# A change to a kernel

A Trainium2 kernel in raw Bass. Each change is traced through the code before it is run; then its result is given, and at the end why.

## The inputs

From the reference program:

~~~python
D_MODEL = 1024
BATCH = 1
SEQ = 512
DEPTH = 1
GRID_W = 64
CTX_LEN = 256
D_MIX = D_MODEL
GLA_WIDTH = D_MIX // 2
POOL_WIDTH = D_MIX - GLA_WIDTH
GLA_HEADS = 4
GLA_DV = GLA_WIDTH // GLA_HEADS
GLA_DK = GLA_DV // 2
GLA_QK = GLA_HEADS * GLA_DK
GATE_RANK = 16
GATE_NORMALIZER = 16.0
GLA_CHUNK = 64
POOL_GROUPS = 4
POOL_GC = POOL_WIDTH // POOL_GROUPS
POOL_WINDOWS = (2, 4, 8, 16)
N_EXPERTS = 32
TOP_K = 4
D_FF = D_MODEL
SWIGLU_LIMIT = 7.0
SWIGLU_ALPHA = 1.702
EXPERT_BLOCK = 128
N_MOD = 6
EPS = 1e-6
D_IN = 2 * GLA_QK + 2 * GLA_WIDTH + 2 * GATE_RANK + POOL_WIDTH
SPLIT_POINTS = (GLA_QK, 2 * GLA_QK, 2 * GLA_QK + GLA_WIDTH, 2 * GLA_QK + 2 * GLA_WIDTH,
                2 * GLA_QK + 2 * GLA_WIDTH + GATE_RANK, 2 * GLA_QK + 2 * GLA_WIDTH + 2 * GATE_RANK)
DEPTH_2 = 2
PLE_DIM = 256
ROPE_THETA = 10000.0
NORM_EPS = 1e-6
Q_BLOCK = 128
RET_WIDTH = D_MODEL // 2
RET_HEADS = 8
RET_HEAD_DIM = RET_WIDTH // RET_HEADS
RET_CHUNK = 128
S5_GROUP = 16
S5_STATE = 64
def setup_inputs(seed=0):
    out = dict(first_inputs(seed))
    for name, value in second_inputs(seed + 1).items():
        if name != "x":
            out[name + "_2"] = value
    return out
def setup_inputs(seed=0):
    import zlib
    import numpy as np
    out = dict(_drawn_inputs(seed))
    spreads = {}
    factors = {'gla_norm_w': 4.098, 'b_gu': 5.493, 'b_down': 6.488, 'diff_lambda_q1_2': 6.033}
    for name, (base, spread) in spreads.items():
        noise = np.random.default_rng([zlib.crc32(name.encode()), seed]).standard_normal(out[name].shape)
        drawn = base * np.exp(spread * noise) if base else spread * noise
        out[name] = __import__('jax').numpy.asarray(drawn.astype(out[name].dtype))
    for name, factor in factors.items():
        out[name] = (out[name] * factor).astype(out[name].dtype)
    return out
~~~

## The kernel

This version passes the check below. Parts that the changes do not touch are left out, as marked.

~~~python
import numpy as np
import concourse.bass as bass
from concourse import mybir
F32 = mybir.dt.float32
F32R = mybir.dt.float32r
BF16 = mybir.dt.bfloat16
I32 = mybir.dt.int32
U32 = mybir.dt.uint32
ALU = mybir.AluOpType
ACT = mybir.ActivationFunctionType
AX = mybir.AxisListType
EPS = 1e-6
NRING = 18
SLOT = 1024
NUNIT = 4
UNIT = 1024
ARENA = 24064
# ... lines 18 to 20 left out
def const_tables():
# ... lines 22 to 31 left out
    out["iota"] = np.tile(np.arange(128, dtype=f), (128, 1))
    out["tok"] = (p[:, None] + 128 * np.arange(4)[None, :]).astype(f)
    out["pmod"] = np.tile((p % 32).astype(f)[:, None], (1, 4))
# ... lines 35 to 67 left out
        lo = w // 2
# ... lines 69 to 101 left out
class Side:
    def __init__(self, e, sem, at, frees):
        self.e, self.sem, self.at, self.frees = e, sem, at, frees
        self.n, self.seen, self.jobs, self.slow = 0, {}, [], []
        self.u, self.limit, self.squares, self.loop, self.pair = 0, None, 2, None, False
    def wait_ge(self, sem, value):
        if value > self.seen.get(sem, 0):
            self.seen[sem] = value
            if self.loop is None:
                self.e.wait_ge(sem, value)
            else:
                j, per, after = self.loop
                self.e.wait_ge(sem, j * per.get(sem, 0) + value)
                self.e.sem_inc(after, 1)
# ... lines 116 to 119 left out
    def inc(self, ins, key=None):
# ... lines 121 to 124 left out
    def note(self, key):
        self.at[key if isinstance(key, tuple) else (key,)] = self.n
    def own(self):
        self.wait_ge(self.sem, self.n)
    def free(self, name):
        if not self.at.known:
            self.frees.setdefault(name, []).append((self.sem, self.n))
# ... lines 132 to 137 left out
    def step(self):
        if not self.advance(self.jobs) or self.pair:
            self.advance(self.slow)
    def finish_jobs(self):
        while self.jobs:
            self.step()
    def finish_all(self):
        while self.jobs or self.slow:
            self.step()
class Vector(Side):
    def tt(self, o, x, y, op, key=None):
        self.own()
        self.inc(self.e.tensor_tensor(o, x, y, op), key)
    def ts(self, o, x, s1, s2, op0, op1, key=None):
        self.own()
        if op1 is None:
            self.inc(self.e.tensor_scalar(o, x, s1, None, op0), key)
        else:
            self.inc(self.e.tensor_scalar(o, x, s1, s2, op0, op1), key)
    def stt(self, o, x, s, y, op0, op1, key=None):
        self.own()
        self.inc(self.e.scalar_tensor_tensor(out=o, in0=x, scalar=s, in1=y, op0=op0, op1=op1), key)
    def copy(self, o, x, key=None):
        self.own()
        self.inc(self.e.tensor_copy(o, x), key)
    def recip(self, o, x, key=None):
        self.own()
        self.inc(self.e.reciprocal(o, x), key)
    def reduce(self, o, x, op, key=None):
        self.own()
        self.inc(self.e.tensor_reduce(o, x, AX.X, op), key)
    def scan(self, o, x, y, key=None):
        self.own()
        self.inc(self.e.tensor_tensor_scan(o, x, y, 0.0, ALU.mult, ALU.add), key)
    def fill(self, o, x, key=None):
# ... lines 173 to 175 left out
    def act(self, o, x, f, key=None, bias=None, scale=None, accum=None):
        kw = {}
        if bias is not None:
            kw["bias"] = bias
        if scale is not None:
            kw["scale"] = scale
        if accum is not None:
            kw["accum_out"] = accum
        self.own()
        self.inc(self.e.activation(o, x, f, **kw), key)
    def copy(self, o, x, key=None):
        self.act(o, x, ACT.Copy, key)
class Tensor(Side):
    def __init__(self, e, sem, at, frees, banks, ident):
        Side.__init__(self, e, sem, at, frees)
        self.banks, self.ident = banks, ident
        self.turn, self.inuse, self.cur, self.prev = 0, [], {}, {}
    def turns(self, sem, at, loop):
        x = Tensor(self.e, sem, at, self.frees, self.banks, self.ident)
        x.loop = loop
        return x
    def bank(self, name, held=(), at=None):
        b = at
        while b is None:
            b = self.turn % 8
            self.turn += 1
            if b in held or b in self.inuse:
                b = None
        self.banks[name] = b
        self.prev[name] = self.cur.get(b)
        self.cur[b] = name
        return b
    def claim(self, name):
        for sem, value in self.frees.get(self.prev[name], ()):
            self.wait_ge(sem, value)
    def mm(self, o, l_, r_, start, stop, key=None, count=False):
        ins = self.e.matmul(o, l_, r_, start=start, stop=stop, skip_group_check=True)
        if count or key is not None:
            self.inc(ins, key)
    def mm3(self, o, l_, x, start, stop, key=None, count=False):
        (lh, ll), (rh, rl) = l_, x
# ... lines 217 to 222 stand in the diff
        if count or key is not None:
            self.inc(ins, key)
class Piece:
    def __init__(self, i, src, kt, n, split, slot):
        self.i, self.src, self.kt, self.n, self.split = i, src, kt, n, split
# ... lines 228 to 230 left out
        self.before = slot[3]
# ... lines 232 to 234 left out
        self.i, self.w, self.k0, self.kt, self.n = i, piece, k0, kt, piece.n
class Stream:
    def __init__(self, tag, slots):
        self.tag, self.slots = tag, list(slots)
        self.pieces, self.units, self.raws = [], [], []
    def plan(self, src, kt, n, split=True):
# ... lines 241 to 255 left out
def build(nc, ins, out):
    TOFF, _ = table_offsets()
    I = ins
    def sb(name, shape, dt=F32):
        return nc.alloc_sbuf_tensor(name, shape, dt)
    H = sb("H", [128, 8 * 512])
    KC = sb("KC", [128, 256])
    COLS = sb("COLS", [128, 160])
    MOD = sb("MOD", [128, 96])
    SM = sb("SM", [128, 256])
    BPT = sb("BPT", [128, 1536])
    base = (nc.sbuf_base + 31) // 32 * 32
    ar = nc.alloc_sbuf_tensor_at("arena", [128, ARENA], F32, offset=base)
    arr = nc.alloc_sbuf_tensor_at("arena_r", [128, ARENA], F32R, offset=base)
# ... lines 270 to 273 left out
    PB = [PS[:, i * 512:(i + 1) * 512] for i in range(8)]
    hm_d = nc.dram_tensor("hm_scratch", (512, 1024), F32).ap()
    y_d = nc.dram_tensor("y_scratch", (NBLK * 128, 1024), F32).ap()
    ident = KC[:, 0:128]
    ones = KC[:, 128:256]
# ... lines 279 to 283 left out
    s_hm = [sem("s_hm0"), sem("s_hm1")]
# ... lines 285 to 292 left out
    def pe(*key):
        return s_pe, at_pe[key]
    def dve(*key):
        return s_dve, at_dve[key]
    def act(*key):
        return s_act, at_act[key]
    def pool(*key):
        return s_pool, at_pool[key]
    def loaded(name):
        return s_ld.get(name), n_ld.get(name, 0)
    def load(q, name, dst, src, first=True):
        if name not in s_ld:
            s_ld[name] = sem("s_ld_" + name)
        if not at_pe.known:
            n_ld[name] = n_ld.get(name, 0) + 16
        q.e.dma_start(dst, src).then_inc(s_ld[name], 16)
    def a(lo, n, shape=None):
        v = ar[:, lo:lo + n]
        return v if shape is None else v.rearrange("p (a b) -> p a b", b=shape)
    def r(lo, n, shape=None):
        v = arr[:, lo:lo + n]
        return v if shape is None else v.rearrange("p (a b) -> p a b", b=shape)
# ... lines 315 to 320 left out
    def bank_of(name):
        return PB[banks[name]] if name in banks else PB[0]
    LOOPS = {}
    def all_wait(q, key):
        q.note(("all", key))
        barrier_of(q, key)
    def barrier_of(q, key):
        for table, s_ in ((at_pe, s_pe), (at_dve, s_dve), (at_act, s_act)):
            q.wait_ge(s_, table["all", key])
    def land(q, w):
        q.wait_ge(w.sem, w.landed)
    def fetch(s, st, i):
        w = st.pieces[i]
        if w.before is not None:
            if w.before[0] == "gathered":
                barrier_of(s, "moe")
                s.wait_ge(s_g[0], 16)
            elif w.before[0] == "all":
                barrier_of(s, w.before[1])
            elif w.before[0] == "pool":
                s.wait_ge(*pool(w.before[1]))
            else:
                s.wait_ge(*st.pe(*w.before))
        dst = place(w.base, w.kt * w.n).rearrange("p (a b) -> p a b", b=w.n)
        s.e.dma_start(dst, w.src()).then_inc(w.sem, 16)
    def unit_tiles(u):
        m, o, lo = u.kt * u.n, (u.i % NUNIT) * UNIT, u.w.base + u.k0 * u.n
        return WU[:, o:o + m], place(lo, m), place(lo, m, True)
    def conv_hi(q, st, i):
        if i < len(st.units) and (q.limit is None or i < q.limit):
            u = st.units[i]
            h, raw, _ = unit_tiles(u)
            land(q, u.w)
            if i >= NUNIT:
                q.wait_ge(*st.used(i - NUNIT))
            q.inc(q.e.activation(h, raw, ACT.Copy), (st.tag, "hi", i))
    def conv_lo(q, st, i):
        if i < len(st.units) and (q.limit is None or i < q.limit):
            u = st.units[i]
            h, raw, lo = unit_tiles(u)
            land(q, u.w)
            q.wait_ge(*st.hi(i))
            q.inc(q.e.tensor_tensor(lo, raw, h.bitcast(F32), ALU.subtract), (st.tag, "lo", i))
    def take_unit(p, st):
        u = st.units[p.u]
        p.u += 1
        h, _, lo = unit_tiles(u)
        return u, h.rearrange("p (a b) -> p a b", b=u.n), lo.rearrange("p (a b) -> p a b", b=u.n)
    def raw_tile(w):
        return place(w.base, w.kt * w.n).rearrange("p (a b) -> p a b", b=w.n)
    def main_stream(tag, slots):
        st = Stream(tag, slots)
        st.pe = pe
        st.used = lambda i: pe(tag, "used", i)
        st.hi = lambda i: act(tag, "hi", i)
        st.lo = lambda i: dve(tag, "lo", i)
# ... lines 377 to 379 left out
    def plan_cols(st, w, kt, lo, n, split=True):
        kp = SLOT // n
        for k in range(0, kt, kp):
            g = min(kp, kt - k)
            st.plan(lambda w=w, k=k, g=g, lo=lo, n=n: wsrc(w[k * 128:(k + g) * 128, :], lo, n), g, n, split)
    w_ada, w_in = I["w_ada"][0], I["w_in"][0]
    SLOTS = [[s_ring[i], ARENA + i * SLOT, 0, None] for i in range(NRING)]
    MORE = [[s_more[i], lo, 0, ("gathered",)] for i, lo in enumerate(
        [14336 + 1024 * n for n in range(5)] + [20480 + 1024 * n for n in range(3)])]
    PARK = SLOTS[9:]
    W = main_stream("w", SLOTS[0:9])
    for c in (0, 2, 1, 3):
        plan_cols(W, w_ada, 8, c * 512, 512, False)
    for lo, n in ((0, 512), (1536, 128), (512, 512), (1024, 512), (1568, 512)):
        plan_cols(W, w_in, 8, lo, n)
    for g in range(4):
        for h in range(2):
# ... lines 397 to 413 stand in the diff
            widen()
            W.plan(lambda k=k: src(k), 1, 1024)
    def plan_gu(e, what):
        cs = slice(what * 1024, what * 1024 + 1024)
# ... lines 418 to 488 left out
    def units_of(width, kt):
        return -(-kt // (UNIT // width))
    def dense(q, conv, st, widths, kt, evac, mode="fm", ntile=4, between=None):
        for c, width in enumerate(widths):
            nt = (width // 128) if mode == "fm" else ntile
            n_u = units_of(width, kt)
            def last(c=c, nt=nt):
                for m in range(nt):
                    evac(c, m)
            dense_units(st, q.u, n_u, conv, q, last, between if c == 0 else None)
            q.u += n_u
    def dense_pe(p, st, name, widths, x_of, kt, mode="fm", ntile=4, n=512, after=None, between=None):
        for c, width in enumerate(widths):
            nt = (width // 128) if mode == "fm" else ntile
            bs = [p.bank((name, c, m)) for m in range(nt)]
            p.inuse.extend(bs)
            k0 = 0
            while k0 < kt:
                u, h, l_ = take_unit(p, st)
                last = k0 + u.kt == kt
                for m in range(nt):
                    key = (name, c, m)
                    o = PB[bs[m]]
                    if m == 0:
                        p.wait_ge(*st.lo(u.i))
                    if k0 == 0:
                        p.claim(key)
                    for k in range(u.kt):
                        kk = k0 + k
                        end = k == u.kt - 1
                        stop = last and end
                        if mode == "fm":
                            xh, xl, tok = x_of(kk)
                            if tok is not None:
                                p.wait_ge(*tok)
                            ms = slice(m * 128, (m + 1) * 128)
                            p.mm3(o[:, 0:n], (h[:, k, ms], l_[:, k, ms]), (xh, xl), kk == 0, stop,
                                  key if stop else None, end)
                        else:
                            xh, xl, tok = x_of(kk, m)
                            if tok is not None:
                                p.wait_ge(*tok)
# ... lines 531 to 537 left out
                if between is not None and c == 0:
                    between(i)
                if not last:
                    p.step()
# ... lines 542 to 547 stand in the diff
    HC = a(6400, 2048, 256)
    R1, count = [], [0, 0]
    def vec(name, src, n, half=0):
        R1.append((name, count[half], n, half, src))
# ... lines 552 to 580 left out
        for name, at, n, half, src in R1:
            load(q, "rows", rows[at:at + n, half * 128:half * 128 + 128], src)
    def load_pe(p):
        p.wait_ge(*loaded("kc"))
        p.wait_ge(*loaded("x"))
# ... lines 586 to 590 left out
        p.wait_ge(*loaded("ctx"))
# ... lines 592 to 597 left out
        p.wait_ge(*loaded("rows"))
# ... lines 599 to 617 left out
    mcol = MOD[:, :].rearrange("p (j s) -> p j s", s=2)
# ... lines 619 to 622 left out
    def M(i, k, s=0):
        return mcol[:, i * 8 + k, s:s + 1]
# ... lines 625 to 629 left out
    def sumsq_pe(p, tag, nk, T, sq, mat=None, held=()):
# ... lines 631 to 636 left out
    def root1_dve(v, tag, nk, T, r_, scale):
        v.wait_ge(*pe("sumsq", tag, nk - 1))
# ... lines 639 to 643 left out
    def root3_dve(v, tag, r_):
        v.wait_ge(*act("root", tag))
        v.recip(r_, r_, ("rms", tag))
    def ada_pe(p, c):
        key = ("ada", c)
        b = p.bank(key)
        p.inuse.append(b)
        w = None
        for k in range(8):
            if k % 2 == 0:
                w = W.raws[RAW_ADA[c] + k // 2]
                land(p, w)
            if k == 0:
                p.wait_ge(*act("silu c"))
                p.claim(key)
            p.mm(PB[b][0:2, :], cc[:, k, :], raw_tile(w)[:, k % 2, :], k == 0, k == 7, count=k % 2 == 1)
            if k % 2 == 1:
                p.note(w.done)
            if k == 3:
                yield
        p.note(("ada", c))
        p.inuse.remove(b)
        yield
        b = p.bank(("adat", c))
        p.wait_ge(*act("ada", c))
        p.claim(("adat", c))
        mr = ada_row(c)
        for j in range(4):
            p.tp(PB[b][:, 2 * j:2 * j + 2], mr[:, j * 128:(j + 1) * 128], ("adat", c) if j == 3 else None)
        yield
    def ada_act(q, c):
        yield
        q.wait_ge(*pe("ada", c))
        if c > 4:
            q.wait_ge(*pe("adat", c - 1))
        q.copy(ada_row(c), bank_of(("ada", c))[0:2, :], ("ada", c))
        q.free(("ada", c))
        yield
        yield
# ... lines 683 to 695 stand in the diff
    def mod_act(q):
        q.limit = U_IN
        q.wait_ge(*dve("all", "cols"))
# ... lines 699 to 716 left out
    def mod_pe(p):
# ... lines 718 to 720 left out
        for c in FIRST:
            part = ada_pe(p, c)
# ... lines 723 to 728 left out
        for _ in turn[0]:
# ... lines 730 to 760 left out
    MX = a(2560, 4096, 512)
# ... lines 762 to 770 left out
    def proj_pe(p):
        bs = [p.bank(("qk", m)) for m in range(6)]
        for u_ in range(4):
            u, h, l_ = take_unit(p, W)
            p.wait_ge(*W.lo(u.i))
            for m in range(4):
                ms = slice(m * 128, (m + 1) * 128)
# ... lines 778 to 795 left out
        u, h, l_ = take_unit(p, W)
        p.wait_ge(*W.lo(u.i))
        for lo, n, xh, xl in ((0, 512, HXh, HXl), (512, 256, HCh, HCl)):
# ... lines 799 to 847 left out
        for lo, n in ((0, 512), (512, 256)):
# ... lines 849 to 899 left out
    def pw(lo, n, shape=None):
# ... lines 901 to 941 left out
        for lo, dst, nm in ((0, B0, "s5_b_re_2"), (64, B0, "s5_b_im_2"), (64, BI, "s5_b_re_2"), (0, BI, "s5_b_im_2")):
            load(g, "s5b", dst[lo:lo + 64, :, :], I[nm][0].rearrange("g p c -> p g c"))
        for lo, nm in ((0, "s5_c_re_2"), (64, "s5_c_im_2")):
# ... lines 945 to 1171 left out
    BC = a(18688, 3072, 768)
# ... lines 1173 to 1189 left out
        for _ in range(4):
            yield
    def gates_dve(v):
# ... lines 1193 to 1201 left out
        for h in range(2):
# ... lines 1203 to 1205 left out
            for c4 in (2 * h, 2 * h + 1):
                src, dst = f1[:, (c4 % 2) * 768:(c4 % 2) * 768 + 768], BC[:, c4, :]
                if h:
                    src, dst = src[:, ::-1], dst[:, ::-1]
# ... lines 1210 to 1261 left out
    def decay_products(v, ci):
# ... lines 1263 to 1265 left out
        v.wait_ge(*act("e all", ci))
# ... lines 1267 to 1269 left out
    def gla_pe(p):
        for ht in range(2):
            OB = [p.bank(("o", ht, hl)) for hl in range(2)]
            p.inuse.extend(OB)
            for d in range(2):
# ... lines 1275 to 1322 left out
                for hl in range(2):
                    ps = slice(hl * 64, hl * 64 + 64)
                    for n in range(8):
                        ns = slice(n * 64, (n + 1) * 64)
                        p.mm(PB[OB[hl]][:, ns], ST[ps, n, hl * 128:(hl + 1) * 128], QBs[ci % 2][ps, ns], False,
# ... lines 1328 to 1334 stand in the diff
            sumsq_pe(p, ("head", ht, hl), 1, 512, [sqo[hl]])
        yield
        yield
# ... lines 1338 to 1341 left out
        for hl in range(2):
# ... lines 1343 to 1348 left out
        for hl in range(2):
# ... lines 1350 to 1355 left out
        for hl in range(2):
# ... lines 1357 to 1359 left out
        for hl in range(2):
# ... lines 1361 to 1366 left out
    def gla_act(q):
# ... lines 1368 to 1393 left out
        all_wait(q, "gla end")
    def gla_dve(v):
        for ht in range(2):
            for d in range(2):
# ... lines 1398 to 1405 left out
                v.wait_ge(*loaded("mask"))
# ... lines 1407 to 1418 left out
                for i, n in enumerate(ORDER[d]):
# ... lines 1420 to 1431 left out
                    if i % 4 == 3:
                        v.step()
                if ci < 3:
                    decay_products(v, ci + 1)
# ... lines 1436 to 1451 stand in the diff
            q.wait_ge(*pe("ssq", "mlp", k - q.squares))
        q.act(sqt(q, k), hk(k), ACT.Square, ("sq", "mlp", k))
        q.act(HM[:, k, :], hk(k), ACT.Copy, ("hm", k), scale=gm2[:, k:k + 1])
        yield
    def tile_pe(p, k):
        if k == 0:
            p.inuse.append(p.bank("ssq"))
            p.inuse.append(p.bank("logits"))
            yield
        b, bl = p.banks["ssq"], p.banks["logits"]
        p.wait_ge(*act("sq", "mlp", k))
        if k == 0:
            p.claim("ssq")
            p.claim("logits")
        for m in range(4):
            p.mm(PB[b][:, 2 * m:2 * m + 2], sqt(p, k)[:, m * 128:(m + 1) * 128], ones[:, 0:2], k == 0 and m == 0, k == 7,
                 ("ssq", "mlp", k) if m == 3 else None)
        p.wait_ge(*act("hm", k))
        for t in range(4):
            p.mm(PB[bl][:, t * 32:(t + 1) * 32], HM[:, k, t * 128:(t + 1) * 128], wr[:, k, :], k == 0 and t == 0, k == 7,
                 "logits" if k == 7 and t == 3 else None)
        yield
    def tile_dve(v, k):
        yield
    def shift_pe(p):
        bs = [p.bank(("shift", c)) for c in range(3)]
        p.wait_ge(*loaded("router"))
# ... lines 1479 to 1523 stand in the diff
            kk = c * 4 + m
            v.wait_ge(*pe(name, c, m))
            b = bank_of((name, c, m))[:, :]
            if gcol is None:
                v.tt(hk(kk), b, hk(kk), ALU.add, ("resid", tag, kk))
            else:
                v.stt(hk(kk), b, gcol(kk), hk(kk), ALU.mult, ALU.add, ("resid", tag, kk))
            v.free((name, c, m))
            if tag is not None:
                v.jobs.append(tile_dve(v, kk))
        return f
    def none(c, m):
# ... lines 1536 to 1546 stand in the diff
        return lambda k: (hl[0][:, k, :], hl[1][:, k, :], dve("parts", tag, k))
# ... lines 1548 to 1652 stand in the diff
    MXI = a(o + 160, 32, 8).bitcast(U32)
    IDF = a(o + 192, 32, 8)
# ... lines 1655 to 1663 left out
    T3 = a(o + 2128, 512)
    BK4 = a(o + 2640, 16)
# ... lines 1666 to 1672 stand in the diff
    IDXI = a(K0, NBLK).bitcast(I32)
    DEST = a(K0 + 48, 16).bitcast(I32)
# ... lines 1675 to 1681 left out
    def route_dve(v):
# ... lines 1683 to 1695 left out
        for name in ("tri", "iota", "tok", "pmod", "sel"):
            v.wait_ge(*loaded("t_" + name))
# ... lines 1698 to 1723 left out
        for src, tmp, res in ((BLK, T2, BK4), (OFF, T3, OF4)):
# ... lines 1725 to 1737 left out
        v.wait_ge(*pe("slots"))
# ... lines 1739 to 1744 left out
        v.ts(XE, XE, 31.0, None, ALU.min, None)
        v.ts(SELX, XE, pmod[:, 0:1], None, ALU.is_equal, None, "selb")
        v.copy(SI[:, 0:16], XE)
# ... lines 1748 to 1753 stand in the diff
        v.tt(W4, W4, SS.unsqueeze(2).to_broadcast([128, 4, 4]), ALU.mult)
    def route_act(q):
# ... lines 1756 to 1770 stand in the diff
            p.wait_ge(*dve("slots", i // 4))
            if i == 0:
                p.claim("slots")
            p.mm(PB[b][:, 0:48], LH[:, i, :], RH[:, i, :], i == 0, i == 15, "slots" if i == 15 else None)
# ... lines 1775 to 1796 left out
        p.bank(name, at=0)
        p.claim(name)
        p.bank(name, at=1)
# ... lines 1800 to 1817 left out
    def rows_pe(p, z, b, xh, xl, k, name):
        u, wh, wl = take_unit(p, z.st)
        p.wait_ge(*z.st.hi(u.i))
# ... lines 1821 to 1824 left out
        p.wait_ge(*z.st.lo(u.i))
# ... lines 1826 to 1828 left out
    def gu_pe(p, z, e, i, what, lhs, after=None):
# ... lines 1830 to 1867 left out
    def sel(e):
        x = SELB[0:96, e:e + 1] if e < 32 else SELX[0:96, 0:1]
# ... lines 1870 to 1876 stand in the diff
            def beside_gate(k):
                if e and k == 2:
# ... lines 1879 to 1931 left out
    def gather_rows(g, i, idx, s_):
        g.e.indirect_dma_start(out=XG[i], out_offset=None, in_=hm_d,
                               in_offset=bass.IndirectOffsetOnAxis(ap=idx, axis=0)).then_inc(s_, 16)
    def moe_pool(g):
        g.wait_ge(*dve("idx"))
# ... lines 1937 to 1942 stand in the diff
            gather_rows(g, e % 2, IDXI[:, e:e + 1], s_g[e % 2])
    def rows_stored(q):
# ... lines 1945 to 1955 left out
    LW.used = lambda i: (s_lp, lt_pe["l", "used", i])
    LW.hi = lambda i: (s_la, lt_act["l", "hi", i])
    LW.lo = lambda i: (s_lv, lt_dve["l", "lo", i])
# ... lines 1959 to 1984 left out
    def loop_sp(s):
        def body(x):
# ... lines 1987 to 1990 left out
            x.wait_ge(*LOOP.act("rows", "x"))
# ... lines 1992 to 2032 left out
    def loop_pe(p):
        def body(x):
            xturn_pe(x, LOOP, "x", 0, (s_lx, 16))
            x.wait_ge(*LOOP.dve("sel"))
# ... lines 2037 to 2041 left out
    def xw(lo, n, shape=None):
# ... lines 2043 to 2156 left out
        S = bank_of("ssq0")[:, 0:8].rearrange("p (t s) -> p t s", s=2)
# ... lines 2158 to 2481 left out
        for _ in range(8):
# ... lines 2483 to 2585 left out
    SS3 = a(8192, 2048, 512)
    sp = parts(10240, 4)
    mxp = (r(8192, 4096, 512), r(14336, 4096, 512))
    def s5_in_pe(p):
# ... lines 2590 to 2599 left out
        p.wait_ge(*loaded("t_jm"))
# ... lines 2601 to 2610 left out
        p.wait_ge(*loaded("s5kk"))
# ... lines 2612 to 2631 left out
    def s5_late_load(g):
        g.wait_ge(s_gsd, 16)
        g.wait_ge(s_wwd, 16)
        barrier_of(g, "ret done")
# ... lines 2636 to 2640 left out
    def s5_scan_dve(v):
        v.copy(D0, R8.unsqueeze(2).to_broadcast([128, 32, 64]))
        v.fill(D0[:, :, 0:1], 0.0)
        v.wait_ge(*loaded("s5ww"))
# ... lines 2645 to 2659 left out
    def out5(q, g0):
        name = ("y5g", g0)
        src = bank_of(name)[0:64, :].rearrange("p (g t c) -> p t g c", t=8, c=16)
# ... lines 2663 to 2678 left out
    def s5_out_pe(p):
# ... lines 2680 to 2684 left out
        p.wait_ge(*dve("xs"))
        p.wait_ge(*loaded("s5gs"))
# ... lines 2687 to 2695 left out
        for j in range(4):
            yv = PB[j][:, :].rearrange("p (n t) -> p t n", t=8)
            for s_ in range(8):
                p.mm(yv[:, s_, :], YN[:, s_, j * 128:(j + 1) * 128], ident[0:64, 0:64], False, s_ == 7,
# ... lines 2700 to 2709 stand in the diff
        dense(v, conv_lo, X, [512], 4, f)
    def mixed_act(q):
        split_act(q, "mix2", mxp, lambda k: MX2[:, k, :])
# ... lines 2713 to 2787 left out
    def embedding_pe(p, l):
        def f(i):
            if i == 3:
                p.wait_ge(*loaded(f"p{l}"))
# ... lines 2792 to 2836 left out
        dense(q, conv_hi, X, [512, 512], 8, ev_g, between=beside_act(q, f"ple{l}"))
# ... lines 2838 to 2867 left out
        dense(v, conv_lo, X, [512, 512], 8, ev_g, between=beside_dve(v, f"ple{l}"))
# ... lines 2869 to 2943 left out
        nk = (i + 1) * 128
# ... lines 2945 to 2954 left out
    def exps_dve(v, u):
        i, q, p = u % 4, u % 2, u % 3
        nk = (i + 1) * 128
# ... lines 2958 to 2963 left out
    def exps_act(q, u):
        i, b, p = u % 4, u % 2, u % 3
        nk = (i + 1) * 128
# ... lines 2967 to 2969 left out
        for s_ in range(2):
            q.act(EE[p][s_][:, 0:nk], PB[2 * b + s_][:, 0:nk], ACT.Exp, ("exp", u),
                  bias=mxc[p][:, s_:s_ + 1], scale=0.125, accum=dnc[p][:, s_:s_ + 1])
# ... lines 2973 to 2991 left out
    def turned_act(q, u):
        i, p = u % 4, u % 2
        nk = (i + 1) * 128
# ... lines 2995 to 3036 left out
    def head_dve(v, h):
# ... lines 3038 to 3046 left out
        v.wait_ge(*act("head root", h))
# ... lines 3048 to 3090 left out
    def out_tiles_pe(p):
        for t in range(4):
            for h in range(2):
                name = ("tile out", t, h)
                b = p.bank(name)
                for k in range(4):
                    p.wait_ge(*dve("resid", "fin2", 4 * h + k))
# ... lines 3098 to 3107 left out
    def out_tiles_act(q):
        root_act(q, "fin2")
        for t in range(4):
            q.wait_ge(*dve("root", "fin2"))
# ... lines 3112 to 3126 left out
    def program_pe(p):
        load_pe(p)
        all_wait(p, "cols")
        mod_pe(p)
        p.slow, p.pair = [s5_small_pe(p)], True
# ... lines 3132 to 3138 stand in the diff
        router_pe(p)
        route_pe(p)
        p.note(("all", "moe"))
        moe_pe(p)
        rows_stored(p)
        all_wait(p, "experts done")
# ... lines 3145 to 3148 left out
        all_wait(p, "ret in")
        all_wait(p, "ret qd")
        heads_pe(p)
        all_wait(p, "ret done")
# ... lines 3153 to 3155 left out
        all_wait(p, "s5 done")
        dense_pe(p, X, "glu", [512], of_parts("ss", sp), 4)
        all_wait(p, "glu done")
# ... lines 3159 to 3162 left out
        all_wait(p, "qkv done")
# ... lines 3164 to 3168 left out
    def program_act(q):
        load_act(q)
        all_wait(q, "cols")
        mod_act(q)
        q.slow, q.pair = [s5_small_act(q)], True
# ... lines 3174 to 3180 stand in the diff
        router_act(q)
        route_act(q)
        q.note(("all", "moe"))
        moe_act(q)
        rows_stored(q)
        all_wait(q, "experts done")
# ... lines 3187 to 3194 left out
        all_wait(q, "ret in")
        all_wait(q, "ret qd")
        heads_act(q)
        all_wait(q, "ret done")
# ... lines 3199 to 3201 left out
        all_wait(q, "s5 done")
        glu_act(q)
        all_wait(q, "glu done")
# ... lines 3205 to 3208 left out
        all_wait(q, "qkv done")
# ... lines 3210 to 3214 left out
    def program_dve(v):
        load_dve(v)
        all_wait(v, "cols")
        mod_dve(v)
        v.slow, v.pair = [s5_small_dve(v)], True
# ... lines 3220 to 3226 stand in the diff
        router_dve(v)
        route_dve(v)
        v.note(("all", "moe"))
        moe_dve(v)
        rows_stored(v)
        all_wait(v, "experts done")
# ... lines 3233 to 3239 left out
        all_wait(v, "ret in")
        decayed_dve(v)
        all_wait(v, "ret qd")
        heads_dve(v)
        all_wait(v, "ret done")
        s5_scan_dve(v)
        all_wait(v, "s5 done")
        glu_dve(v)
        all_wait(v, "glu done")
# ... lines 3249 to 3252 left out
        all_wait(v, "qkv done")
# ... lines 3254 to 3256 left out
        gains_dve(v)
        ple_dve(v, 1, "fin2", None)
        out_tiles_dve(v)
# ... lines 3260 to 3266 stand in the diff
        loop_pool(g)
        combine_pool(g)
        rot_load(g)
# ... lines 3270 to 3273 left out
        barrier_of(g, "qkv done")
        embedding_load(g, 1)
    def program_sp(s):
# ... lines 3277 to 3284 left out
        barrier_of(s, "experts done")
# ... lines 3286 to 3294 left out
    LOOPS.update(p=(s_lp, lt_pe), v=(s_lv, lt_dve), a=(s_la, lt_act), g=(s_lg, lt_pool), s=(None, Table()))
# ... lines 3296 to 3305 left out
    with nc.Block() as block:
        @block.tensor
        def _(eng):
            program_pe(Tensor(eng, s_pe, at_pe, frees, banks, ident))
        @block.scalar
        def _(eng):
            program_act(Scalar(eng, s_act, at_act, frees))
        @block.vector
        def _(eng):
            program_dve(Vector(eng, s_dve, at_dve, frees))
        @block.gpsimd
        def _(eng):
            program_pool(Vector(eng, s_pool, at_pool, frees))
        @block.sync
        def _(eng):
# ... lines 3321 to 3344 left out
~~~

## The check

Each version is built for the chip and then run in the instruction-level simulator with its race detector on. The run must end, and the outputs must be finite and agree with the reference within bounds. A version can fail by a data race, a semaphore race, a deadlock, NaN or inf, wrong values, a read of memory that it has not written, or a refusal by the build. The simulator fills memory that was never written with NaN and refuses most reads of bytes that still belong to an earlier tile.

## Change 1, to the kernel above

~~~diff
--- before.py
+++ after.py
@@ -217,6 +217,8 @@
         self.mm(o, lh, rh, start, False)
         self.mm(o, lh, rl, False, False)
         self.mm(o, ll, rh, False, stop, key, count)
+    def turn_more(self, o, x, start):
+        self.e.matmul(o, x, self.ident, start=start, stop=False, is_transpose=True, skip_group_check=True)
     def tp(self, o, x, key=None, count=False):
         k = x.shape[0]
         ins = self.e.transpose(o, x, self.ident[0:k, 0:k])
@@ -397,17 +399,20 @@
             W.plan(lambda g=g, h=h: I["ptab"][g, h * 256:(h + 1) * 256, :].rearrange("(j p) n -> p j n", p=128), 2, 512,
                    False)
     W.plan(lambda: I["w_pool"][0].rearrange("g c d -> c g d"), 4, 128, False)
-    for c in range(4, 12):
+    for c in range(4, 10):
         plan_cols(W, w_ada, 8, c * 512, 512, False)
     U_IN = len(W.units)
-    for c in range(2):
-        plan_cols(W, I["w_out"][0], 8, c * 512, 512)
+    plan_cols(W, w_ada, 8, 5120, 512, False)
+    plan_cols(W, I["w_out"][0], 8, 0, 512)
+    plan_cols(W, w_ada, 8, 5632, 512, False)
+    for x in PARK:
+        x[3] = ("pool", "s5 parked")
+    W.slots = PARK[0:4] + W.slots
+    plan_cols(W, I["w_out"][0], 8, 512, 512)
     N_FIRST = len(W.pieces)
     def widen():
         if len(W.pieces) == N_FIRST + 9:
-            for x in PARK:
-                x[3] = ("pool", "s5 parked")
-            W.slots = PARK + MORE + W.slots
+            W.slots = PARK[4:] + PARK[0:4] + MORE + [x for x in W.slots if x not in PARK]
     last_id = [0]
     def plan_moe(src):
         for k in range(8):
@@ -542,6 +547,35 @@
             for b in bs:
                 p.inuse.remove(b)
             p.step()
+    def by_tiles(q, c, evac):
+        for m in range(4):
+            evac(c, m)
+            q.step()
+            q.step()
+    def by_tiles_pe(p, st, name, c, x_of, kt, after):
+        units = [take_unit(p, st) for _ in range(units_of(512, kt))]
+        for m in range(4):
+            key, ms = (name, c, m), slice(m * 128, (m + 1) * 128)
+            b = p.bank(key)
+            p.inuse.append(b)
+            p.claim(key)
+            k0 = 0
+            for u, h, l_ in units:
+                p.wait_ge(*st.lo(u.i))
+                for k in range(u.kt):
+                    xh, xl, tok = x_of(k0 + k)
+                    if tok is not None:
+                        p.wait_ge(*tok)
+                    end = k0 + k == kt - 1
+                    p.mm3(PB[b], (h[:, k, ms], l_[:, k, ms]), (xh, xl), k0 + k == 0, end, key if end else None,
+                          k == u.kt - 1)
+                if m == 3:
+                    p.note((st.tag, "used", u.i))
+                k0 += u.kt
+            p.inuse.remove(b)
+            after(c, m)
+            p.step()
+            p.step()
     xt = a(256, 4096, 1024)
     ct = a(4352, 2048, 1024)
     rows = a(22784, 256)
@@ -683,13 +717,15 @@
     def ada_dve(v, c):
         yield
         yield
+        add_ada(v, c)
+        yield
+    def add_ada(v, c):
         v.wait_ge(*pe("adat", c))
         v.own()
         v.inc(v.e.tensor_tensor(
             mcol[:, 4 * c:4 * c + 4, :], bank_of(("adat", c))[:, 0:8].rearrange("p (j s) -> p j s", s=2),
             C("bada", 4 * c, 4).unsqueeze(2).to_broadcast([128, 4, 2]), ALU.add), ("ada", c))
         v.free(("adat", c))
-        yield
     RAW_ADA = [4 * FIRST.index(c) if c < 4 else 25 + 4 * (c - 4) for c in range(12)]
     def ada_row(c):
         return ar[0:2, c * 512:c * 512 + 512] if c < 4 else ar[0:2, 22272:22784]
@@ -1328,7 +1364,7 @@
                              d == 1 and n == 7, ("o", ci, hl) if n == 7 else None)
             p.jobs.append(head_norm_pe(p, ht, OB))
         p.finish_all()
-        all_wait(p, "gla end")
+        p.note(("all", "gla end"))
     def head_norm_pe(p, ht, OB):
         yield
         for hl in range(2):
@@ -1436,16 +1472,17 @@
                 v.step()
             v.jobs.append(head_norm_dve(v, ht))
         v.finish_all()
-        all_wait(v, "gla end")
+        v.note(("all", "gla end"))
     def sqt(q, k):
         return a(21504 + (k % q.squares) * 512, 512)
-    rt = SM[:, 80:88]
+    rt, rs = SM[:, 80:88], SM[:, 72:80]
     gm2 = SM[:, 64:72]
     HM = a(0, 4096, 512)
     wr = a(23040, 256, 32)
-    br, brow = ar[0:1, 23296:23328], ar[0:1, 23328:23360]
-    srow = [ar[0:1, 23360:23872], ar[0:1, 22528:23040]]
-    SROW, BROW = a(20480, 1024), a(23904, 32)
+    br, brow, BROW = ar[0:1, 23296:23328], ar[0:1, 23328:23360], a(23904, 32)
+    S3 = SM[:, 204:228].rearrange("p (k x) -> p k x", x=3)
+    R3 = SM[:, 192:204].rearrange("p (t x) -> p t x", x=3)
+    srow, rrow = arr[0:3, 20480:21504], arr[0:3, 22528:23040]
     def tile_act(q, k):
         q.wait_ge(*dve("resid", "mlp", k))
         if k >= q.squares:
@@ -1479,45 +1516,38 @@
         p.wait_ge(*dve("gm2"))
         for c in range(3):
             p.claim(("shift", c))
+        p.wait_ge(*dve("shift parts"))
         for k in range(8):
-            p.mm(PB[bs[k // 4]][0:1, (k % 4) * 128:(k % 4 + 1) * 128], M(3, k), ident, k % 4 == 0, k % 4 == 3,
+            p.mm(PB[bs[k // 4]][0:3, (k % 4) * 128:(k % 4 + 1) * 128], S3[:, k, :], ident, k % 4 == 0, k % 4 == 3,
                  ("shift", k // 4) if k % 4 == 3 else None)
         for k in range(8):
             p.mm(PB[bs[2]][0:1, 0:32], M(3, k), wr[:, k, :], k == 0, False)
         p.mm(PB[bs[2]][0:1, 0:32], ones[0:1, 0:1], br, False, True, ("shift", 2))
         yield
         yield
+        b = p.bank("shifts")
         p.wait_ge(*dve("shift rows"))
-        for c in range(3):
-            b = p.bank(("shifts", c))
-            p.claim(("shifts", c))
-            x = srow[c] if c < 2 else brow
-            p.mm(PB[b][:, 0:x.shape[1]], ones[0:1, :], x, True, True, ("shifts", c))
+        p.claim("shifts")
+        p.mm(PB[b][:, 0:32], ones[0:1, :], brow, True, True, "shifts")
         yield
         yield
     def shift_act(q):
-        yield
-        yield
-        yield
-        for c in range(2):
-            q.wait_ge(*pe("shifts", c))
-            q.copy(SROW[:, c * 512:(c + 1) * 512], bank_of(("shifts", c))[:, :], ("shifts", c))
-            q.free(("shifts", c))
-        yield
+        for _ in range(4):
+            yield
     def shift_dve(v):
         yield
         for c in range(2):
             v.wait_ge(*pe("shift", c))
-            v.copy(srow[c], bank_of(("shift", c))[0:1, :])
+            v.copy(srow[:, c * 512:(c + 1) * 512], bank_of(("shift", c))[0:3, :])
             v.free(("shift", c))
         v.wait_ge(*pe("shift", 2))
         v.copy(brow, bank_of(("shift", 2))[0:1, 0:32], "shift rows")
         v.free(("shift", 2))
         yield
         yield
-        v.wait_ge(*pe("shifts", 2))
-        v.copy(BROW, bank_of(("shifts", 2))[:, 0:32])
-        v.free(("shifts", 2))
+        v.wait_ge(*pe("shifts"))
+        v.copy(BROW, bank_of("shifts")[:, 0:32])
+        v.free("shifts")
         yield
     def resid(v, name, gcol=None, tag=None):
         def f(c, m):
@@ -1536,11 +1566,11 @@
         return None
     def parts(lo, nk):
         return r(lo, nk * 512, 512), r(lo + nk * 512, nk * 512, 512)
-    def split_act(q, tag, hl, src, nk=8):
-        for k in range(nk):
+    def split_act(q, tag, hl, src, ks=range(8)):
+        for k in ks:
             q.act(hl[0][:, k, :], src(k), ACT.Copy, ("high", tag, k))
-    def split_dve(v, tag, hl, src, nk=8):
-        for k in range(nk):
+    def split_dve(v, tag, hl, src, ks=range(8)):
+        for k in ks:
             v.wait_ge(*act("high", tag, k))
             v.tt(hl[1][:, k, :], src(k), hl[0][:, k, :].bitcast(F32), ALU.subtract, ("parts", tag, k))
     def of_parts(tag, hl):
@@ -1548,105 +1578,137 @@
     BP = BPT[:, :].bitcast(BF16)
     b_raw = ar[0:96, 14848:17920]
     b_part = ar[0:96, 17920:19456].bitcast(BF16)
-    def biases_load(q):
+    def biases_pool(g):
+        barrier_of(g, "gla end")
+        load(g, "router", wr, I["w_router"][0].rearrange("(j p) n -> p j n", p=128))
+        load(g, "router", br, I["b_router"])
         for j in range(3):
-            load(q, "bias", b_raw[32 * j:32 * j + 32, 0:2048], I["b_gu"][0])
-            load(q, "bias", b_raw[32 * j:32 * j + 32, 2048:3072], I["b_down"][0])
-    def biases_act(q):
-        q.wait_ge(*dve("bias one"))
+            load(g, "bias", b_raw[32 * j:32 * j + 32, 0:2048], I["b_gu"][0])
+            load(g, "bias", b_raw[32 * j:32 * j + 32, 2048:3072], I["b_down"][0])
+        tab(g, "tri", 19456)
+        tab(g, "iota", 19584)
+        tab(g, "tok", 19712)
+        tab(g, "pmod", 19716)
+        tab(g, "sel", 19720)
+        g.wait_ge(*loaded("bias"))
+        g.ts(b_raw[:, 1024:2048], b_raw[:, 1024:2048], 1.0, None, ALU.add, None)
         for j in range(3):
-            if j:
-                q.wait_ge(*dve("bias rest", j - 1))
-            q.copy(b_part, b_raw, ("bias part", j))
-            q.copy(BP[32 * j:32 * j + 32, :], b_part[32 * j:32 * j + 32, :], "biases")
-            yield
-    def biases_dve(v):
-        v.wait_ge(*loaded("bias"))
-        v.ts(b_raw[:, 1024:2048], b_raw[:, 1024:2048], 1.0, None, ALU.add, None, "bias one")
-        for j in range(3):
-            yield
-            if j < 2:
-                v.wait_ge(*act("bias part", j))
-                v.tt(b_raw, b_raw, b_part, ALU.subtract, ("bias rest", j))
-    def biases_pe(p):
-        for _ in range(3):
-            yield
+            for c in range(0, 3072, 1024):
+                rows = slice(32 * j, 32 * j + 32)
+                g.copy(b_part[:, c:c + 1024], b_raw[:, c:c + 1024])
+                g.copy(BP[rows, c:c + 1024], b_part[rows, c:c + 1024], "biases")
+                if j < 2:
+                    g.tt(b_raw[:, c:c + 1024], b_raw[:, c:c + 1024], b_part[:, c:c + 1024], ALU.subtract)
     mixp = parts(6656, 8)
     def tab(q, name, at):
         o, n = TOFF[name]
         load(q, "t_" + name, a(at, n), I["tabs"][:, o:o + n])
     tri, iota, tokc, pmod, selc = a(19456, 128), a(19584, 128), a(19712, 4), a(19716, 4), a(19720, 32)
+    def last_ada_pe(p, tails):
+        for x in tails:
+            for _ in x:
+                yield
+            yield
+    def last_ada_act(q):
+        yield
+        q.wait_ge(*pe("adat", 10))
+        q.copy(ada_row(11), bank_of(("ada", 11))[0:2, :], ("ada", 11))
+        q.free(("ada", 11))
+        yield
+        for _ in range(2):
+            yield
+    def last_ada_dve(v):
+        for c in (10, 11):
+            add_ada(v, c)
+            yield
+            yield
     def out_act(q):
         q.limit = None
-        load(q, "router", wr, I["w_router"][0].rearrange("(j p) n -> p j n", p=128))
-        load(q, "router", br, I["b_router"])
-        biases_load(q)
-        tab(q, "tri", 19456)
-        tab(q, "iota", 19584)
-        tab(q, "tok", 19712)
-        tab(q, "pmod", 19716)
-        tab(q, "sel", 19720)
-        for i in range(U_IN, U_IN + NUNIT):
-            conv_hi(q, W, i)
-        q.slow += [shift_act(q), biases_act(q)]
-        split_act(q, "mix", mixp, lambda k: MX[:, k, :])
-        dense(q, conv_hi, W, [512, 512], 8, lambda c, m: q.jobs.append(tile_act(q, c * 4 + m)))
+        for u in range(NUNIT):
+            conv_hi(q, W, U_IN + u)
+            split_act(q, "mix", mixp, lambda k: MX[:, k, :], range(2 * u, 2 * u + 2))
+        q.wait_ge(*pe("ada", 10))
+        q.copy(ada_row(10), bank_of(("ada", 10))[0:2, :], ("ada", 10))
+        q.free(("ada", 10))
+        q.slow += [last_ada_act(q), shift_act(q)]
+        tile = lambda c, m: q.jobs.append(tile_act(q, c * 4 + m))
+        dense(q, conv_hi, W, [512], 8, tile)
+        by_tiles(q, 1, tile)
+        q.u += 4
     def out_dve(v):
         v.limit = None
-        for i in range(U_IN, U_IN + NUNIT):
-            conv_lo(v, W, i)
-        v.slow += [shift_dve(v), biases_dve(v)]
-        split_dve(v, "mix", mixp, lambda k: MX[:, k, :])
         v.ts(gm2, mcol[:, 32:40, 0], 1.0, None, ALU.add, None)
         v.tt(gm2, gm2, C("nmlp", 0, 8), ALU.mult, "gm2")
-        dense(v, conv_lo, W, [512, 512], 8, resid(v, "out", lambda k: M(2, k), "mlp"))
+        v.copy(S3[:, :, 0].bitcast(F32R), mcol[:, 24:32, 0])
+        v.copy(S3[:, :, 2].bitcast(F32R), mcol[:, 24:32, 0])
+        v.tt(S3[:, :, 1], mcol[:, 24:32, 0], S3[:, :, 0], ALU.subtract, "shift parts")
+        for u in range(NUNIT):
+            conv_lo(v, W, U_IN + u)
+            split_dve(v, "mix", mixp, lambda k: MX[:, k, :], range(2 * u, 2 * u + 2))
+        v.slow += [last_ada_dve(v), shift_dve(v)]
+        add = resid(v, "out", lambda k: M(2, k), "mlp")
+        dense(v, conv_lo, W, [512], 8, add)
+        by_tiles(v, 1, add)
+        v.u += 4
     def out_pe(p):
-        p.slow += [shift_pe(p), biases_pe(p)]
-        dense_pe(p, W, "out", [512, 512], of_parts("mix", mixp), 8,
-                 after=lambda c, m: p.jobs.append(tile_pe(p, c * 4 + m)))
+        tails = [ada_pe(p, c) for c in (10, 11)]
+        for x in tails:
+            next(x)
+            next(x)
+        p.slow += [last_ada_pe(p, tails), shift_pe(p)]
+        tile = lambda c, m: p.jobs.append(tile_pe(p, c * 4 + m))
+        dense_pe(p, W, "out", [512], of_parts("mix", mixp), 8, after=tile)
+        by_tiles_pe(p, W, "out", 1, of_parts("mix", mixp), 8, tile)
     xs = [a(6144, 1024), a(7168, 1024)]
     def router_dve(v):
-        v.finish_jobs()
+        v.finish_all()
         v.wait_ge(*pe("ssq", "mlp", 7))
         v.ts(rt, bank_of("ssq")[:, 0:8], 1.0 / 1024, EPS, ALU.mult, ALU.add, "var")
         v.free("ssq")
         v.wait_ge(*act("root mlp"))
-        v.recip(rt, rt, "rms mlp")
-        v.finish_all()
+        v.recip(rt, rs, "rms mlp")
+        v.wait_ge(*act("root parts"))
+        v.tt(R3[:, :, 2], rs.rearrange("p (t x) -> p t x", x=2)[:, :, 0], R3[:, :, 0], ALU.subtract, "root parts")
     def router_act(q):
-        q.finish_jobs()
+        q.finish_all()
         q.wait_ge(*dve("var"))
-        q.act(rt, rt, ACT.Sqrt, "root mlp")
-        q.finish_all()
+        q.act(rs, rt, ACT.Sqrt, "root mlp")
+        q.act(R3[:, :, 0:2].bitcast(F32R), rs.rearrange("p (t x) -> p t x", x=2), ACT.Copy, ("root parts",))
+        q.wait_ge(*pe("root row"))
+        q.copy(rrow, bank_of("root row")[0:3, :], "root row")
+        q.free("root row")
         q.wait_ge(*dve("rms mlp"))
         for t in range(4):
             for h in range(2):
                 q.wait_ge(*pe("hmt", t, h))
                 if t >= 2:
                     q.wait_ge(s_hm[t % 2], 16)
-                q.act(xs[t % 2][:, h * 512:(h + 1) * 512], bank_of(("hmt", t, h))[:, :], ACT.Copy, ("row", t, h),
+                q.act(xs[t % 2][:, h * 512:(h + 1) * 512], bank_of(("hmt", t, h))[:, :], ACT.Copy,
                       scale=rt[:, 2 * t:2 * t + 1])
                 q.free(("hmt", t, h))
-    def rows_pool(g):
-        for t in range(4):
-            for h in range(2):
-                x = xs[t % 2][:, h * 512:(h + 1) * 512]
-                g.wait_ge(*act("row", t, h))
-                g.tt(x, x, SROW[:, h * 512:(h + 1) * 512], ALU.add)
-            g.own()
-            g.e.dma_start(hm_d[t * 128:(t + 1) * 128, :], xs[t % 2]).then_inc(s_hm[t % 2], 16)
+            q.own()
+            q.e.dma_start(hm_d[t * 128:(t + 1) * 128, :], xs[t % 2]).then_inc(s_hm[t % 2], 16)
+        for i in range(NUNIT):
+            conv_hi(q, W, q.u + i)
     def router_pe(p):
-        p.finish_jobs()
+        p.finish_all()
         p.inuse.remove(p.banks["ssq"])
         p.inuse.remove(p.banks["logits"])
-        p.finish_all()
+        b = p.bank("root row")
+        p.wait_ge(*dve("root parts"))
+        p.claim("root row")
+        for t in range(4):
+            p.tp(PB[b][0:3, t * 128:(t + 1) * 128], R3[:, t, :], "root row" if t == 3 else None)
     def rows_out_pe(p, t):
         for h in range(2):
             key = ("hmt", t, h)
             b = p.bank(key)
             p.claim(key)
             for k in range(4):
-                p.tp(PB[b][:, k * 128:(k + 1) * 128], HM[:, 4 * h + k, t * 128:(t + 1) * 128], key if k == 3 else None)
+                p.turn_more(PB[b][:, k * 128:(k + 1) * 128], HM[:, 4 * h + k, t * 128:(t + 1) * 128], k == 0)
+            p.wait_ge(*act("root row"))
+            p.wait_ge(*dve("shift rows"))
+            p.mm(PB[b][:, :], rrow[:, t * 128:(t + 1) * 128], srow[:, h * 512:(h + 1) * 512], False, True, key)
     o = 8500
     LG = a(o, 128, 32)
     MXV = a(o + 128, 32, 8)
@@ -1666,7 +1728,7 @@
     OF4 = a(o + 2656, 16)
     XE = a(o + 2672, 16)
     SS = a(o + 2688, 4)
-    LH, RH, RP = r(12288, 2048, 128), r(11392, 768, 48), a(15360, 768, 48)
+    LH, RH, RP = r(12288, 2048, 128), r(11392, 768, 48), a(4096, 768, 48)
     PF = a(o + 2700, 128, 32)
     DF = a(o + 2832, 16)
     K0 = 20000
@@ -1748,6 +1810,8 @@
         v.ts(XI[:, 31:32], XI[:, 31:32], 1.0, 0.0, ALU.subtract, ALU.max)
         v.copy(SI[:, 16:17], XI[:, 31:32])
         v.copy(DEST, DF)
+        for i in range(NUNIT):
+            conv_lo(v, W, v.u + i)
         v.wait_ge(*act("weights"))
         v.reduce(SS, W4, ALU.add)
         v.recip(SS, SS)
@@ -1756,15 +1820,14 @@
         q.wait_ge(*dve("logits"))
         q.act(WTS, WTS, ACT.Exp, "weights")
     def route_pe(p):
-        for t in range(2):
-            rows_out_pe(p, t)
+        rows_out_pe(p, 0)
         b = p.bank("ranks")
         p.wait_ge(*dve("sel"))
         p.claim("ranks")
         sel_ = a(o + 240, 128)
         p.mm(PB[b][:, 0:128], tri, sel_, True, True)
         p.mm(PB[b][:, 128:256], ones, sel_, False, True, "ranks")
-        for t in range(2, 4):
+        for t in range(1, 4):
             rows_out_pe(p, t)
         b = p.bank("slots")
         for i in range(16):
@@ -1870,7 +1933,7 @@
         return x.to_broadcast([96, 128])
     def moe_pe(p):
         p.wait_ge(*dve("selb"))
-        p.wait_ge(*act("biases"))
+        p.wait_ge(*pool("biases"))
         xturn_pe(p, MOE, 0, 0, gathered(0))
         for e in range(N_BLK):
             i = e % 2
@@ -1937,6 +2000,7 @@
         g.wait_ge(*pe("hmt", 3, 1))
         for s_ in s_hm:
             g.wait_ge(s_, 32)
+        g.own()
         for e in range(N_BLK):
             if e >= 2:
                 g.wait_ge(*pe("xg", e - 2))
@@ -2700,10 +2764,10 @@
                      ("y5", j) if s_ == 7 else None)
         del p.inuse[:]
     def glu_act(q):
-        split_act(q, "ss", sp, lambda k: SS3[:, k, :], 4)
+        split_act(q, "ss", sp, lambda k: SS3[:, k, :], range(4))
         dense(q, conv_hi, X, [512], 4, leave_as(q, "glu", lambda c, m: a(2048 + m * 512, 512), ACT.Sigmoid))
     def glu_dve(v):
-        split_dve(v, "ss", sp, lambda k: SS3[:, k, :], 4)
+        split_dve(v, "ss", sp, lambda k: SS3[:, k, :], range(4))
         def f(c, m):
             v.wait_ge(*act("glu", 0, m))
             v.tt(MX2[:, 4 + m, :], SS3[:, m, :], a(2048 + m * 512, 512), ALU.mult, ("glu", m))
@@ -3132,7 +3196,7 @@
         proj_pe(p)
         all_wait(p, "proj")
         p.slow += [pool_pe(p), s5_large_pe(p), ada_pe(p, 4), ada_pe(p, 5), ada_pe(p, 6), s5_turn_pe(p)]
-        p.slow += [ada_pe(p, c) for c in range(7, 12)]
+        p.slow += [ada_pe(p, c) for c in range(7, 10)]
         gla_pe(p)
         out_pe(p)
         p.pair = False
@@ -3174,7 +3238,7 @@
         proj_act(q)
         all_wait(q, "proj")
         q.slow += [pool_act(q), s5_large_act(q), ada_act(q, 4), ada_act(q, 5), ada_act(q, 6), s5_turn_act(q)]
-        q.slow += [ada_act(q, c) for c in range(7, 12)]
+        q.slow += [ada_act(q, c) for c in range(7, 10)]
         gla_act(q)
         out_act(q)
         q.pair = False
@@ -3220,7 +3284,7 @@
         proj_dve(v)
         all_wait(v, "proj")
         v.slow += [pool_dve(v), s5_large_dve(v), ada_dve(v, 4), ada_dve(v, 5), ada_dve(v, 6), s5_turn_dve(v)]
-        v.slow += [ada_dve(v, c) for c in range(7, 12)]
+        v.slow += [ada_dve(v, c) for c in range(7, 10)]
         gla_dve(v)
         out_dve(v)
         v.pair = False
@@ -3260,7 +3324,7 @@
     def program_pool(g):
         s5_load(g)
         s5_pool(g)
-        rows_pool(g)
+        biases_pool(g)
         moe_pool(g)
         rows_stored(g)
         barrier_of(g, "experts done")
~~~

### Trace

1. Hunks in order.
- `turn_more`: an fp32 transposing matmul with a free `start` flag and no increment.
- Plan: ada 10, `w_out` 0, ada 11 in the nine slots; `w_out` 1 in `PARK[0:4]`; `widen` reordered.
- `by_tiles`, `by_tiles_pe`: chunk 1 of "out", one bank at a time.
- `add_ada` split out; PE and DVE only note "gla end".
- New `rs`, `S3`, `R3` in `SM`; `srow` = `arr[0:3, 20480:21504]`, `rrow` = `arr[0:3, 22528:23040]`.
- Shift rows have three parts; `SROW` goes; `split_*` take ranges.
- Bias splitting and table loads move to Pool.
- `last_ada_*`, new `out_*` and `router_*`; ACT issues the `hm_d` stores.
- `rows_out_pe` adds a K=3 matmul; `RP` moves to 4096; four late `conv_hi`/`conv_lo`; `g.own()` in `moe_pool`; program lists end at ada 9.

2. Slots. `SLOT // 512` = 2, so each chunk is 4 pieces. In rotation from slot s: ada 10 takes s..s+3, `w_out` 0 takes s+4..s+7, ada 11 takes s+8, s, s+1, s+2. PE runs ada 10 before ada 11 and notes `w.done` at each odd k, so ada 11 never needs a `w_out` unit to be used. The unsplit pieces keep their relative order, so `25 + 4 * (c - 4)` still indexes them. `PARK[4:]` keeps ("pool", "s5 parked"). `Stream.plan` and `s5_pool` are left out.

3. Dropped barrier at "gla end". ACT still runs `all_wait(q, "gla end")`. DVE's `conv_lo` waits `st.hi(i)` and `split_dve` waits `act("high", ...)`, both after that barrier. Pool's loads follow `barrier_of(g, "gla end")`. `srow` lies in the old `BC` range (18688 to 21760); its write waits `pe("shift", c)`, which follows `loaded("router")` and hence the barrier. `gm2` and `S3` read `mcol` 24:40 (ada 6 to 9), which DVE wrote by the end of `finish_all`, and `own()` precedes each op. Other users of `SM[:, 72:80]` and `SM[:, 192:228]` are left out.

4. Does `sqt` clash with the late ada row? `ada_row(11)` is 22272:22784 and `sqt` for odd k is 22016:22528, so they overlap on partitions 0 and 1. The steps, with `pair` true:
- PE: step 1 "adat" 10, step 2 empty, step 3 "adat" 11, then the last unit of chunk 0.
- ACT: the copy of row 10 precedes `dense`; step 2 waits `pe("adat", 10)` and writes row 11.
- `tile_act(1)` waits `dve("resid", "mlp", 1)`, which waited `pe("out", 0, 1)`, a count above "adat" 11.
The Trainium skill, "PSUM — Partial Sum Buffer", states that matmuls start and complete in program order, so the read of row 11 is over before the square lands. `rrow` also overlaps the row, and its write waits `pe("root row")`, later still. This rests on three `p.step()` calls inside the chunk, which `if not last: p.step()` gives for 4 units.

5. Banks, from turn b with `inuse` taken as empty. ada 10 = b, ada 11 = b+1, out (0, m) = b+2..b+5, adat = b+6, b+7. Step 4 gives "ssq" b and "logits" b+1, claimed after ACT's frees of the ada banks. Then (1,0) = b+2, shift = b+3..b+5, (1,1) = b+6, "shifts" = b+7, (1,2) = b+2, (1,3) = b+3. Every claim waits on a DVE free earlier in the step order: "shift rows" at DVE step 6 comes before PE step 7, and `pe("shifts")` is awaited at DVE step 8. The route phase has "root row" b+4, hmt b+5 and b+6, ranks b+7, then b and b+1 after the frees of "ssq" and "logits". The `free("logits")` line is left out. No cycle forms.

6. Units. `by_tiles_pe` holds U_IN+4..7 at once, which is exactly `NUNIT` = 4 buffers. `dense_units` is left out; the prologue of `NUNIT` conversions implies a look-ahead of four, which covers them during chunk 0. `used` is noted only at `m == 3`, after a counted matmul (`k == u.kt - 1`). With `q.u += 4`, units U_IN+8..11 are converted at the end of `router_act`, each waiting `used(i - NUNIT)`. DVE's `conv_lo` waits those `hi`. ACT reaches them after hmt (3,1), which needs only `dve("sel")`, earlier in `route_dve`. `act("weights")` is awaited after them. The chain resolves.

7. Values. `S3` = (hi, lo, hi) of the shift and `R3` = (hi, hi, lo) of `rs`; the pairs of `rs` are equal because "ssq" uses `ones[:, 0:2]`. The K=3 product is hi·hi + hi·lo + lo·hi, which is root × shift to within lo·lo. Scaling by `rt` = 1/`rs` returns the shift that `rows_pool` used to add. `v.recip(rt, rs)` overwrites `rt` after `act("root mlp")`; the write of `R3[:, :, 2]` follows `act("root parts")`; PE waits `dve("root parts")`. All three columns and rows are written before they are read, `srow` and `rrow` through `arr`, the name that reads them.

8. Does the last matmul add onto the transposes? k = 0 has `start` and clears the bank's bits; k = 1..3 find their columns clear and overwrite. The same PSUM page states that an fp32 transpose sets the bit on its outputs, unlike a bf16 or fp8 one, and `HM` is fp32. All 512 columns on four quadrants are set, so the matmul with `start` False accumulates. On whether a float32r matmul with three rows is legal, the Trainium skill does not say. The wait `dve("shift rows")` covers both `srow` copies, which precede it on DVE.

9. Stores. ACT runs `q.own()` before each `dma_start`. For t = 2 and 3 it waits `s_hm[t % 2]` at 16 while only one store is outstanding on that semaphore; Pool waits 32. `xs` (6144:8192) overlaps `mixp` (6656:14848) and is written after hmt, behind all "out" matmuls.

10. Pool biases. All operands are in SBUF, with rows starting at 0, 32 and 64. Each op starts with `own()`, the wait that the Trainium skill, "GPSIMD Engine Reference", demands between Pool instructions. Part j is copied before the subtraction for j+1, as before. Can the `MORE` slots (14336 to 19456) overwrite `b_raw` and `b_part` early? Their fetch waits `s_g[0]` at 16, and the first gather is issued after the new `g.own()`, which closes it. `RP` at 4096:4864 has left `b_raw`, starts where `HM` ends, and reuses `MX`, last read by the splits. `moe_pe` waits `pool("biases")`.

11. Weighing. No fault is certain on the printed lines. What stays open is the builder's handling of `is_transpose` with a free `start` and of the three-row float32r matmul, then the unseen `SM` users. The riskiest new access is the square into 22016:22528 over the ada 11 row, closed by `q.wait_ge(*dve("resid", "mlp", k))`. The version is expected to pass.

Verdict before the run: it passes the check (chance of passing: 71 in 100).

### Result

The version failed with a data race.

~~~text
RaceCondition: Single-core race (core 0)
READ(arena_49) without proper synchronization with prior op WRITE(arena_49) that updates s_ld_router to 16, but this READ only waited on s_ld_router >= 0. The prior op is SDMA packets on SWDGE queue 0 (qPoolDynamic) engines 0,1,2,3,4,5,6,7,8,9,10,11,12,13,14,15 (#16 on engine 0).
Prior Instruction I-28647 :  PL DMACopy wait:S[s_act_done]>=139 out=[dt.float32@arena_49_set+23040:[[24064, 128], [32, 8], [1, 32]]] in=[dt.float32@in_w_router_set:[[32, 128], [4096, 8], [1, 32]]] queue=qPoolDynamic mode=Copy oob_is_err=True cce_op=AluOpType.bypass single_packet=False ant_dge_precooked=False  update:S[s_ld_router]+=16
Current Instruction I-1455 :  PE Matmult wait:S[s_act_done]>=159 out=[dt.float32@ps_set+3072:[[4096, 128], [1, 32]]] in=[dt.float32@arena_49_set+23040:[[24064, 128], [1, 32]], dt.float32@arena_49_set:[[24064, 128], [1, 128]]] start_tensor_calc=True stop_tensor_calc=False tile_size=(128, 128) tile_position=(0, 0) 
~~~

## Trying a fix

The read takes `arena_49` from 23040 by 32 columns, which is `wr[:, 0, :]`, with the 128 columns from 0, which are `HM[:, 0, 0:128]`. It is therefore the logits matmul of `tile_pe` for k = 0. Its act wait of 159 covers `HM`, and the unfinished write is the router load of `biases_pool`. `tile_pe` never waits for `loaded("router")`; only `shift_pe` does. Before the change `shift_pe` led `p.slow`, so its wait came at the first step. Now `last_ada_pe` stands in front of it, and a step advances `jobs` before `slow`, so `tile_pe(p, 0)` reaches its logits first. The line `p.slow += [last_ada_pe(p, tails), shift_pe(p)]` set it off. A repair has to put the wait in front of the first use of `wr`; placing it in the reader keeps it valid for any order of the lists. The other printed reads of `wr` and `br` are in `shift_pe`, behind its own wait.

~~~diff
--- before.py
+++ after.py
@@ -1505,4 +1505,6 @@
                  ("ssq", "mlp", k) if m == 3 else None)
         p.wait_ge(*act("hm", k))
+        if k == 0:
+            p.wait_ge(*loaded("router"))
         for t in range(4):
             p.mm(PB[bl][:, t * 32:(t + 1) * 32], HM[:, k, t * 128:(t + 1) * 128], wr[:, k, :], k == 0 and t == 0, k == 7,
~~~

The logits matmul now waits for the full count of both router loads, and PE order covers every later read of `wr`. The loads wait only for the "gla end" barrier and earlier Pool work, so no cycle should arise; `shift_pe` required the same count soon after. The patch adds no counted instruction. The risk is a second fault that this race hid: unseen users of `SM` or of the columns around `srow`, or the accumulating transposes. Chance of passing: 71 in 100.

The patched version passed the check.

The run confirms that the router load lacked a wait ahead of the logits matmul, though not on a chip, where the patched version was not run. The step order in the try rests on the left-out `advance`. The patch cures the fault and keeps the whole change; it gives up only the start of the logits matmuls before both router loads land. Putting `shift_pe` back at the head of `p.slow` would move the "adat" steps that step 4 of the trace counted; no run tested it.

## Why change 1 failed

The deciding rule comes from the Trainium skill, "DMA: Bandwidth & Descriptors": DMA data has landed only once the full semaphore increment has arrived. Before the change `shift_pe` took that wait at the first step of chunk 0, before any `tile_pe` job existed, and PE order then protected `tile_pe`. A chip is exposed too: a late load gives logits from stale bytes. How often was not run.

The trace in hindsight. No step listed the readers of `wr`. Step 1 noted "Bias splitting and table loads move to Pool" without naming the router load. Step 3 used the wait only for `srow`: "`pe("shift", c)`, which follows `loaded("router")`". It did not check that this wait still preceded every PE read of `wr`.

Step 5 held the evidence: "Step 4 gives "ssq" b and "logits" b+1", then "(1,0) = b+2, shift = b+3..b+5". `last_ada_pe` yields four times, so that order puts the start of `shift_pe` at step 5, the step in which `tile_pe(0)` resumes. The printed `step` tries jobs first, and the printed `tile_pe` reads `wr[:, k, :]` with no load wait. Step 11 left this out of what it called open, and named the square as "the riskiest new access" instead.

Step 10 gave `MORE` as "14336 to 19456" and omitted the three slots from 20480 to 23552, which cover `srow`, `rrow` and `wr`. They carry the same `("gathered",)` guard, so this is not a second fault, and the patched version passed. Step 10 also put the page's rule for Pool too widely: the "GPSIMD Engine Reference" asks for the wait where a Pool instruction reads partitions that a different core wrote in the one before, not between every two. The `own()` calls meet it either way.

To carry over. When a change puts a new generator ahead of another in an engine's step list, list the waits that the delayed generator holds, such as a DMA load wait. Then count steps to check that each wait is still issued before the first reader elsewhere on that engine that relied on it.
